# A change to a kernel

A Trainium2 kernel in raw Bass. Each change is traced through the code before it is run; then its result is given, and at the end why.

## The inputs

From the reference program:

~~~python
D_MODEL = 1024
BATCH = 1
SEQ = 256
DEPTH = 2
DEC_BATCH = 8
DEC_SEQ = 1
PAST_LEN = 1024
PAGE_SIZE = 128
N_A_LAYERS = DEPTH // 2
N_B_LAYERS = DEPTH - N_A_LAYERS
CHUNK = 128
D_SGU = 2 * D_MODEL
SGU_GROUPS = 8
SGU_GROUP_DIM = D_SGU // SGU_GROUPS
N_HEADS = 16
QK_NOPE_DIM = 128
QK_ROPE_DIM = 64
V_HEAD_DIM = 128
Q_LORA_RANK = 384
KV_LORA_RANK = 256
ROPE_THETA = 10000.0
D_FF = -(-8 * D_MODEL // (3 * 256)) * 256
ATTN_SCALE = (QK_NOPE_DIM + QK_ROPE_DIM) ** -0.5
EPS = 1e-6
Q_BLOCK = 128
kernel_name = "yoco_chunk_sgu_mla_decoder_step"
_drawn_inputs = setup_inputs
def setup_inputs(seed: int = 0) -> dict:
    key = jax.random.key(seed)
    ks = jax.random.split(key, 26)
    f32 = jnp.float32
    def w(k, shape, fan_in):
        return jax.random.normal(k, shape, f32) * fan_in ** -0.5
    def gain(k, shape):
        return 1.0 + 0.05 * jax.random.normal(k, shape, f32)
    n_pages = PAST_LEN // PAGE_SIZE
    n_used = DEC_BATCH * n_pages
    n_phys = n_used + max(1, n_used // 4)
    perm = jax.random.permutation(ks[3], n_phys)[:n_used]
    page_table = perm.reshape(DEC_BATCH, n_pages).astype(jnp.int32)
    return {
        "x_prompt": jax.random.normal(ks[0], (BATCH, SEQ, D_MODEL), f32),
        "x_sample": jax.random.normal(ks[1], (DEC_BATCH, DEC_SEQ, D_MODEL), f32),
        "cache_kv_latent": jax.random.normal(ks[2], (n_phys, PAGE_SIZE, KV_LORA_RANK), f32),
        "cache_k_rope": jax.random.normal(ks[4], (n_phys, PAGE_SIZE, QK_ROPE_DIM), f32),
        "page_table": page_table,
        "norm_mix": gain(ks[5], (DEPTH, D_MODEL)),
        "sgu_w_in": w(ks[6], (N_A_LAYERS, D_MODEL, 2 * D_SGU), D_MODEL),
        "sgu_v_norm": gain(ks[7], (N_A_LAYERS, D_SGU)),
        "sgu_w_s": 0.5 * w(ks[8], (N_A_LAYERS, SGU_GROUPS, CHUNK, CHUNK), CHUNK),
        "sgu_b_s": 1.0 + 0.1 * jax.random.normal(ks[9], (N_A_LAYERS, SGU_GROUPS, CHUNK), f32),
        "sgu_w_out": w(ks[10], (N_A_LAYERS, D_SGU, D_MODEL), D_SGU),
        "norm_ffn": gain(ks[11], (DEPTH, D_MODEL)),
        "ffn_w_in": w(ks[12], (DEPTH, D_MODEL, 2 * D_FF), D_MODEL),
        "ffn_w_out": w(ks[13], (DEPTH, D_FF, D_MODEL), D_FF),
        "kv_norm": gain(ks[14], (D_MODEL,)),
        "w_dkv": w(ks[15], (D_MODEL, KV_LORA_RANK + QK_ROPE_DIM), D_MODEL),
        "kv_latent_norm": gain(ks[16], (KV_LORA_RANK,)),
        "w_uk": w(ks[17], (KV_LORA_RANK, N_HEADS, QK_NOPE_DIM), KV_LORA_RANK),
        "w_uv": w(ks[18], (KV_LORA_RANK, N_HEADS, V_HEAD_DIM), KV_LORA_RANK),
        "w_dq": w(ks[19], (N_B_LAYERS, D_MODEL, Q_LORA_RANK), D_MODEL),
        "q_norm": gain(ks[20], (N_B_LAYERS, Q_LORA_RANK)),
        "w_uq": w(ks[21], (N_B_LAYERS, Q_LORA_RANK, N_HEADS * (QK_NOPE_DIM + QK_ROPE_DIM)), Q_LORA_RANK),
        "w_o": w(ks[22], (N_B_LAYERS, N_HEADS * V_HEAD_DIM, D_MODEL), N_HEADS * V_HEAD_DIM),
        "final_norm": gain(ks[23], (D_MODEL,)),
    }
def setup_inputs(seed=0):
    import zlib
    import numpy as np
    out = dict(_drawn_inputs(seed))
    spreads = {}
    factors = {'q_norm': 8.0}
    for name, (base, spread) in spreads.items():
        noise = np.random.default_rng([zlib.crc32(name.encode()), seed]).standard_normal(out[name].shape)
        drawn = base * np.exp(spread * noise) if base else spread * noise
        out[name] = __import__('jax').numpy.asarray(drawn.astype(out[name].dtype))
    for name, factor in factors.items():
        out[name] = (out[name] * factor).astype(out[name].dtype)
    return out
~~~

## The kernel

This version passes the check below. Parts that the changes do not touch are left out, as marked.

~~~python
from contextlib import ExitStack
import numpy as np
import concourse.bass as bass
from concourse import mybir
F32 = mybir.dt.float32
F32R = mybir.dt.float32r
I32 = mybir.dt.int32
ACT = mybir.ActivationFunctionType
ALU = mybir.AluOpType
AX = mybir.AxisListType.X
P = 128
D = 1024
NP_, NS = 256, 8
T = NP_ + NS
KD = D // P
# ... lines 16 to 25 left out
KQ = QR // P
# ... lines 27 to 35 left out
BLK = 8
SLAB = BLK * P
RING = 4
AHEAD = 3
# ... lines 40 to 42 left out
STAGES = {}
_s = _n = 0
for _name, _chunks, _slabs in (("v", KS, KS), ("u", KS, KS), ("so", KD, 2 * KD), ("fi0", 0, 2 * KF),
                               ("fo0", KD, FO * KD), ("dq", KQ, KQ), ("kv", 3, 3), ("qa", 0, 3 * PAIRS * KQ // BLK), ("pr", 0, PAIRS),
                               ("wo", KD, 2 * KD), ("fi1", 0, 2 * KF), ("fo1", KD, FO * KD)):
    STAGES[_name] = (_s, _n)
    _s += _slabs
    _n += _chunks
SLABS = _s
NORMS = [("mix0", D, KD), ("v", DS, KS), ("ffn0", D, KD), ("mix1", D, KD), ("q", QR, KQ), ("lat", LAT, KL),
         ("ffn1", D, KD), ("final", D, KD)]
NQ = {name: q for q, (name, _, _) in enumerate(NORMS)}
# ... lines 55 to 60 stand in the diff
            eng.wait_ge(sem, c + k * i)
    else:
        eng.wait_ge(sem, i * k + c if k else c)
def build(nc, xT, w_stream, w_uv, gains, v_gain, lat_gain, q_gain, wsT, ws00_in, bs, cosT, sinT, w_ukT, pages, table,
          y_out, c_out, kr_out, v_out):
    with ExitStack() as ctx:
        def sb(name, shape, dt=F32, c=ctx):
            return c.enter_context(nc.sbuf_tensor(name, shape, dt))
        def sem(name):
            return ctx.enter_context(nc.semaphore(name))
        ps = ctx.enter_context(nc.psum_tensor("ps", [P, 8, 512], F32))
        raw = sb("raw", [P, RING, SLAB])
        whi = sb("whi", [P, RING, SLAB], F32R)
        wlo = sb("wlo", [P, RING, SLAB], F32R)
        h = sb("h", [P, KD, T])
        xhi = sb("xhi", [P, KD, T], F32R)
        xlo = sb("xlo", [P, KD, T], F32R)
        ident = sb("ident", [P, P])
        ones = sb("ones", [P, P])
# ... lines 80 to 86 left out
        gn = sb("gn", [P, 6, KD, 1])
# ... lines 88 to 91 left out
        G = {"mix0": 0, "mix1": 1, "ffn0": 2, "ffn1": 3, "kv": 4, "final": 5}
# ... lines 93 to 142 left out
        def parts(x):
            x = x.rearrange("p a b -> p (a b)")
            return (x[:, 0:3 * T].rearrange("p (a b) -> p a b", a=3),
                    x[:, 0:2 * NP_].rearrange("p (a b) -> p a b", a=2),
                    x[:, 3 * T:3 * T + 6 * P].rearrange("p (a b) -> p a b", a=2),
                    x[:, 3 * T + 6 * P:3 * T + 6 * P + 2 * NP_].rearrange("p (a b) -> p a b", a=2))
        cqhi, vhi, pthi, khi = parts(xhi[:])
        cqlo, vlo, ptlo, klo = parts(xlo[:])
# ... lines 151 to 169 left out
        lw = room(NS, 4 * H).rearrange("p (j h) -> p j h", j=4)
        l4, ll, rr, wn, mn, nsn = (room(NS, H) for _ in range(6))
        wt = room(NS, P).rearrange("p (j h) -> p j h", j=4)
        wnd = room(NS, NS * H).rearrange("p (s h) -> p s h", s=NS)
        nst = room(NS, NS * H).rearrange("p (s h) -> p s h", s=NS)
        cNs = room(NS, LAT)
        selw = room(P, NS * H).rearrange("p (s h) -> p s h", s=NS)
        ols = room(P, KL * H * NS).rearrange("p (c h s) -> p c h s", c=KL, h=H)
# ... lines 178 to 184 stand in the diff
        pages_ready = [sem(f"pages_ready{r}") for r in range(BUFS)]
        v_saved, ckr_saved, y_saved = map(sem, ("v_saved", "ckr_saved", "y_saved"))
        const_done, wsm_done = map(sem, ("const_done", "wsm_done"))
        hi_ready, lo_ready, slab_used = map(sem, ("hi_ready", "lo_ready", "slab_used"))
        psum_read = sem("psum_read")
        sq_done, acc_done, sum_done, root_done, norm_step, rms_ready = map(
            sem, ("sq_done", "acc_done", "sum_done", "root_done", "norm_step", "rms_ready"))
        xhi_done, xlo_done = map(sem, ("xhi_done", "xlo_done"))
        gelu_done, wshi_done, wslo_done, vsr_done, vs_done, vt_done, vthi_done, vtlo_done = map(
            sem, ("gelu_done", "wshi_done", "wslo_done", "vsr_done", "vs_done", "vt_done", "vthi_done", "vtlo_done"))
        mix_done, mixr_done, mbs_done, gt_done, ghi_done, glo_done = map(
            sem, ("mix_done", "mixr_done", "mbs_done", "gt_done", "ghi_done", "glo_done"))
        mbc_done, gsc_done, usc_done = map(sem, ("mbc_done", "gsc_done", "usc_done"))
        silu_done, act_done, ahi_done, alo_done = map(sem, ("silu_done", "act_done", "ahi_done", "alo_done"))
        swap_done, cqr_done, lat_done, cqs_done, cqhi_done, cqlo_done, krs_done, krsin_done, krswap_done, krsum_done, kr_done, krz_done, krhi_done, krlo_done = map(
            sem, ("swap_done", "cqr_done", "lat_done", "cqs_done", "cqhi_done", "cqlo_done", "krs_done", "krsin_done", "krswap_done", "krsum_done", "kr_done", "krz_done", "krhi_done",
                  "krlo_done"))
        gqs_done, c_done, ct_done, cthi_done, ctlo_done, zero_done = map(
            sem, ("gqs_done", "c_done", "ct_done", "cthi_done", "ctlo_done", "zero_done"))
        q_done, qnhi_done, qlow_done, rope_cos, rope_sin, rope_swap, qr_done, qrhi_done, qrlo_done = map(
            sem, ("q_done", "qnhi_done", "qlow_done", "rope_cos", "rope_sin", "rope_swap", "qr_done", "qrhi_done", "qrlo_done"))
        qns_done, qrs_done, qsr_done, ql_done, qla_done, qlb_done, qlt_done, qsla_done, qslb_done = map(
            sem, ("qns_done", "qrs_done", "qsr_done", "ql_done", "qla_done", "qlb_done", "qlt_done", "qsla_done",
                  "qslb_done"))
        k_done, khi_done, klo_done, vhi_done, vlo_done = map(
            sem, ("k_done", "khi_done", "klo_done", "vhi_done", "vlo_done"))
        sc_done, max_done, nm_done, exp_done, ri_done, pn_done, pt_done, pthi_done, ptlo_done = map(
            sem, ("sc_done", "max_done", "nm_done", "exp_done", "ri_done", "pn_done", "pt_done", "pthi_done", "ptlo_done"))
        pv_done, ohi_done, olo_done = map(sem, ("pv_done", "ohi_done", "olo_done"))
        ssc_done, snm_done, sexp_done, spt_done, ptc_done, spv_done, os_done = map(
            sem, ("ssc_done", "snm_done", "sexp_done", "spt_done", "ptc_done", "spv_done", "os_done"))
        new_done, nst_done, nsn_done, cns_done, wz_done, mn_done, dd_done, ww_done, sum_step, wt_done = map(
            sem, ("new_done", "nst_done", "nsn_done", "cns_done", "wz_done", "mn_done", "dd_done", "ww_done",
                  "sum_step", "wt_done"))
        wnd_done, wtt_done, selw_done, ol_done, olc_done, olt_done, ols_done, uvs_done, ov_done, ovt_done, ohis_done, olos_done = map(
# ... lines 220 to 226 stand in the diff
        WO_S = STAGES["wo"][0]
        MID = (0, 2, 3, 4, 6, 7, None, None)
        END = (1, None, None, 5, None, None, None, None)
        JOIN = 5
        def wait_query(e, x):
            if (KQ * x + KQ - 1) % BLK == BLK - 1:
                e.wait_ge(slab_used, QA_S + (KQ * x + KQ) // BLK)
            else:
                e.wait_ge(q_done, x + 1 - (x + 1) // BLK)
        def kr_ready(e):
            e.wait_ge(kr_done, 1)
        def turned_bank(p):
            return ps[:, 5 if p % 2 else 3, 0:T]
        def key_views(bank):
            return ps[:, bank, :].rearrange("p (b k) -> p b k", b=2)
# ... lines 242 to 257 stand in the diff
            sp.dma_start(wsraw[:], wsT).then_inc(sgu_in, 16)
            sp.dma_start(bsb[:].rearrange("p g t -> p (g t)"), bs).then_inc(sgu_in, 16)
            sp.dma_start(ws00[:].rearrange("p g o -> p (g o)"), ws00_in).then_inc(sgu_in, 16)
            sp.dma_start(cosb[:], cosT).then_inc(rope_in, 16)
            sp.dma_start(sinb[:], sinT).then_inc(rope_in, 16)
            sp.dma_start(gl[:].rearrange("p k o -> p (k o)"), lat_gain).then_inc(rope_in, 16)
            sp.dma_start(gq[:].rearrange("p k o -> p (k o)"), q_gain).then_inc(rope_in, 16)
            sp.dma_start(tab[:], table).then_inc(tab_in, 16)
            def load_page(s, g):
                at = sp.value_load(tab[0:1, s * PAGES + g:s * PAGES + g + 1], min_val=0, max_val=PHYS - 1)
                sp.dma_start(pg[:, s % BUFS, g, :], pages[at]).then_inc(pages_ready[s % BUFS], 16)
# ... lines 269 to 271 left out
            f0 = STAGES["fi0"][0]
            for c in range(RING, f0 + 2 * RING):
                load(c)
            sp.wait_ge(tab_in, 16)
            sp.wait_ge(slab_used, f0)
# ... lines 277 to 282 left out
            sp.wait_ge(slab_used, QA_S)
            sp.dma_start(ukT, w_ukT).then_inc(uk_in, 16)
            for c in range(QA_S + 2 * RING, PR_S + 6):
                load(c)
            sp.wait_ge(ql_done, 2)
            load_pages(2)
            load(PR_S + 6)
            for s in range(3, NS):
                sp.wait_ge(spv_done, s - 2)
# ... lines 292 to 294 left out
            sp.wait_ge(spv_done, NS - 2)
            sp.dma_start(uvraw, w_uv).then_inc(uv_in, 16)
            for c in range(PR_S + 9, SLABS):
                load(c)
            for m in range(0, KD, 2):
                sp.wait_ge(y_done, m + 2)
                sp.dma_start(y_out[:, m:m + 2, :], h[:, m:m + 2, :]).then_inc(y_saved, 16)
            sp.wait_ge(y_saved, 16 * KD // 2)
        @block.gpsimd
        def _(pool):
            def splits(first, last):
                def one(c, i=0, k=0):
                    wait(pool, hi_ready, c + 1, i, k)
                    pool.tensor_tensor(wlo[:, c % RING, :], raw[:, c % RING, :], whi[:, c % RING, :].bitcast(F32),
                                       ALU.subtract).then_inc(lo_ready, 1)
                n = (last - first) // RING
                if n > 1:
                    with pool.Fori(0, n) as i:
                        for c in range(RING):
                            one(first + c, i, RING)
                    first += n * RING
                for c in range(first, last):
                    one(c)
            pool.memset(ones[:], 1.0).then_inc(const_done, 1)
            pool.memset(eps[:], EPS).then_inc(const_done, 1)
            pool.memset(one[:], 1.0).then_inc(const_done, 1)
            pool.memset(ident[:], 0.0).then_inc(const_done, 1)
            pool.memset(mask[:], 0.0).then_inc(const_done, 1)
            pool.memset(off_diag[:], 0.0).then_inc(const_done, 1)
            pool.memset(on_diag[:], 1.0).then_inc(const_done, 1)
            pool.memset(strips[:], 0.0).then_inc(const_done, 1)
            pool.wait_ge(const_done, 8)
            pool.affine_select(out=ident[:], in_=ident[:], compare_op=ALU.not_equal, fill=1.0, base=0,
                               pattern=[[-1, P]], channel_multiplier=1).then_inc(const_done, 1)
# ... lines 329 to 340 stand in the diff
                pool.affine_select(out=on_diag[:], in_=on_diag[:], compare_op=ALU.is_ge, fill=0.0, base=0,
                                   pattern=[[-sign, NS], [0, H]], channel_multiplier=sign).then_inc(const_done, 1)
                pool.wait_ge(const_done, 13 if sign == 1 else 15)
            for j in range(4):
# ... lines 345 to 357 stand in the diff
            splits(STAGES["dq"][0] + AHEAD, QA_S + 2 * RING)
            pool.wait_ge(ct_done, 1)
            pool.dma_start(c_out, cT[:]).then_inc(ckr_saved, 16)
            kr_ready(pool)
            pool.dma_start(kr_out, kr[0:ROPE, :]).then_inc(ckr_saved, 16)
            splits(QA_S + 2 * RING, SLABS)
            pool.wait_ge(v_saved, 16)
            pool.wait_ge(ckr_saved, 32)
        @block.scalar
        def _(act):
            def split(c, i=0, k=0):
                if isinstance(i, int) and c + k * i >= SLABS:
                    return
                wait(act, raw_ready[c % RING], 16 * (c // RING + 1), i, 16 * k // RING)
                wait(act, slab_used, c - RING + 1, i, k)
                act.activation(whi[:, c % RING, :], raw[:, c % RING, :], ACT.Copy).then_inc(hi_ready, 1)
            def square(q, m, src, i=0, k=0):
                wait(act, acc_done, ACC0[q] + (max(m - 1, 0) if isinstance(i, int) else m - 1), i, k)
                act.activation(sq[:, m % 2, :], src, ACT.Square).then_inc(sq_done, 1)
            tables = iter(range(2 * len(NORMS) + 1))
            def table(function):
                at = next(tables)
                act.activation(idle[:, at:at + 1], one[:], function)
            def root(name, then=None):
                q = NQ[name]
                act.wait_ge(sum_done, q + 1)
                wait(act, rms_ready, q)
                act.activation(yr[:], ps[:, 4, 0:T], ACT.Abs_reciprocal_sqrt, bias=eps[:, 0:1],
                               scale=1.0 / NORMS[q][1]).then_inc(root_done, 1)
                if then:
                    table(then)
            def prepare(name, m, i=0, k=0):
# ... lines 390 to 392 left out
                    gained(name, at)
                else:
                    act.wait_ge(sq_done, SQ0[NQ[name]] + m + 1)
                    act.activation(h[:, at, :], h[:, at, :], ACT.Copy, scale=gn[:, G[name], at, :]).then_inc(hg_done, 1)
            def gained(name, at):
                act.activation(xhi[:, at, :], h[:, at, :], ACT.Copy,
                               scale=gn[:, G[name], at, :]).then_inc(xhi_done, 1)
# ... lines 400 to 439 stand in the diff
                if not isinstance(i, int) or u_ > 1:
                    vt_hi(u_ - 2, i)
            for u_ in range(4):
                v_chunk(u_, 0)
            with act.Fori(1, KS // 4) as i:
                for u_ in range(4):
                    v_chunk(u_, i)
            for u_ in range(KS - 2, KS):
                vt_hi(u_, 0)
            def gelu_u(u_, i):
                wait(act, psum_read, KS + u_ + 1, i, 4)
                wait(act, gt_done, u_ - 3, i, 4)
                act.activation(u[:, u_ % 4, :], tt[:, u_ % 2, :], ACT.Gelu_apprx_tanh).then_inc(gelu_done, 1)
            gelu_u(0, 0)
            q = NQ["v"]
            table(ACT.Abs_reciprocal_sqrt)
            act.wait_ge(sum_done, q + 1)
            act.activation(yv[:], ps[:, 4, 0:NS + 2], ACT.Abs_reciprocal_sqrt, bias=eps[:, 0:1], scale=1.0 / DS).then_inc(root_done, 1)
            split(KS + 1 + AHEAD)
            def mixing_high(half):
                for c in range(2):
                    act.activation(wshi[:, c, 4 * half:4 * half + 4], wsraw[:, 4 * half:4 * half + 4], ACT.Copy,
                                   scale=Rv[:, NS + c:NS + c + 1]).then_inc(wshi_done, 1)
# ... lines 463 to 465 left out
            table(ACT.Gelu_apprx_tanh)
            gelu_u(1, 0)
            split(KS + 2 + AHEAD)
            mixing_high(1)
            gelu_u(2, 0)
            def u_chunk(u_, i, ahead=True):
# ... lines 472 to 475 left out
                act.activation(ghi[:, i * 4 + u_, :], ps[:, 4 + u_ % 4, 0:T], ACT.Copy).then_inc(ghi_done, 1)
# ... lines 477 to 494 left out
            def ffn_in(layer):
                s0, n0 = STAGES[f"fi{layer}"]
                A0 = KF * layer
                def pair(w, i):
# ... lines 499 to 504 left out
                    act.activation(ahi[:, i * 2 + w, :], ps[:, (n0 + 2 * w + 1) % BANKS, 0:T],
                                   ACT.Copy).then_inc(ahi_done, 1)
# ... lines 507 to 532 left out
            for d in range(KQ):
                act.wait_ge(cqs_done, d + 1)
                act.activation(cqhi[:, d, :], ps[:, d, 0:T], ACT.Copy, scale=gq[:, d, :]).then_inc(cqhi_done, 1)
# ... lines 536 to 545 left out
            def queries(p, done):
                done = splits_up_to(QA_S + KQ * 3 * p // BLK + AHEAD + 1, done)
                for e in range(2):
                    x = 3 * p + 1 + e
                    done = splits_up_to(QA_S + KQ * x // BLK + AHEAD + 1, done)
# ... lines 551 to 554 left out
            done = queries(0, QA_S + AHEAD)
# ... lines 556 to 562 left out
            done = queries(1, done)
            table(ACT.Exp)
            for g in range(1, PAIRS // 2):
                turned_queries(2 * g - 2)
                turned_queries(2 * g - 1)
                done = queries(2 * g, done)
# ... lines 569 to 572 left out
                done = queries(2 * g + 1, done)
# ... lines 574 to 600 left out
            def sample_turned(s):
                act.wait_ge(spt_done, s + 1)
                act.wait_ge(spv_done, s)
                act.activation(pT, key_views(6)[:, :, 0:P], ACT.Copy).then_inc(ptc_done, 1)
            def sample_out(s):
                act.wait_ge(spv_done, s + 1)
                act.activation(os_[:, s, :], ps[:, 7, 0:LAT], ACT.Copy).then_inc(os_done, 1)
            keys_high(0)
            act.wait_ge(ql_done, 1)
            act.activation(qlt[:, 0:2, :], key_views(6), ACT.Copy).then_inc(qla_done, 1)
            for p in range(PAIRS):
                exponentials(p, 0)
                if p == 0:
                    act.wait_ge(qlt_done, 1)
                    act.activation(qsl[:, 0].rearrange("p s (g j) -> p s g j", j=4),
                                   ps[:, 6, :].rearrange("p (g j s) -> p s g j", g=4, j=4)[:, 0:NS],
                                   ACT.Copy).then_inc(qsla_done, 1)
# ... lines 618 to 620 left out
                if p == PAIRS - 1:
                    act.wait_ge(uvs_done, 1)
                    act.activation(ov, ps[:, 6, :], ACT.Copy).then_inc(ov_done, 1)
# ... lines 624 to 626 left out
                if p == JOIN + 1:
                    act.wait_ge(ol_done, 1)
                    act.activation(olt, ps[:, 7, :], ACT.Copy).then_inc(olc_done, 1)
# ... lines 630 to 635 left out
                else:
                    act.wait_ge(ovt_done, 1)
                    act.activation(ohi[:, :, NP_:T], ps[:, 4, :].rearrange("p (h s) -> p h s", h=H)[:, :, 0:NS],
                                   ACT.Copy).then_inc(ohis_done, 1)
# ... lines 640 to 655 left out
        def _(dve):
            def lo_of(out, full, hi):
                return dve.tensor_tensor(out, full, hi.bitcast(F32), ALU.subtract)
# ... lines 659 to 672 left out
            def refined(q, square, y, R):
                dve.wait_ge(root_done, q + 1)
                n = NORMS[q][1]
                dve.scalar_tensor_tensor(out=square, in0=square, scalar=n * EPS, in1=y, op0=ALU.add,
                                         op1=ALU.mult).then_inc(norm_step, 1)
                dve.wait_ge(norm_step, STEPS * q + 1)
                dve.scalar_tensor_tensor(out=square, in0=square, scalar=-0.5 / n, in1=y, op0=ALU.mult,
                                         op1=ALU.mult).then_inc(norm_step, 1)
                dve.wait_ge(norm_step, STEPS * q + 2)
                dve.scalar_tensor_tensor(out=R, in0=square, scalar=1.5, in1=y, op0=ALU.add,
                                         op1=ALU.mult).then_inc(rms_ready, 1)
                dve.wait_ge(rms_ready, q + 1)
            def scaled(out, n, R, i=0, k=0, src=None):
                return dve.tensor_tensor(out, ps[:, n % BANKS, 0:T], R[:], ALU.mult).then_inc(psum_read, 1)
# ... lines 687 to 689 left out
                if name != "final":
                    gained(name, m, at, i, k)
            def gained(name, m, at, i=0, k=0):
                per = 2 if name == "mix1" else 1
                for z, (gain, hi, lo) in enumerate(((name, xhi, xlo), ("kv", x2hi, x2lo))[:per]):
                    wait(dve, xhi_done, X0[name] + per * m + z + 1, i, per * k)
                    dve.scalar_tensor_tensor(out=lo[:, at, :], in0=h[:, at, :], scalar=gn[:, G[gain], at, :],
                                             in1=hi[:, at, :].bitcast(F32), op0=ALU.mult,
# ... lines 698 to 716 stand in the diff
            def vt_lo(u_, i):
                at = i * 4 + u_
                wait(dve, vthi_done, u_ + 1, i, 4)
                lo_of(vtlo[:, at].rearrange("p a b -> p (a b)"), ps[:, 6 + u_ % 2, 0:NP_],
                      vthi[:, at].rearrange("p a b -> p (a b)")).then_inc(vtlo_done, 1)
            def v_chunk(u_, i):
                wait(dve, slab_used, u_ + 1, i, 4)
                wait(dve, gelu_done, u_ - 1, i, 4)
                scaled(tt[:, u_ % 2, :], u_, Ra)
                if not isinstance(i, int) or u_ > 0:
                    add_square(NQ["v"], u_ - 1, i, 4)
                if not isinstance(i, int) or u_ > 1:
# ... lines 729 to 735 left out
            def scaled_u(u_, i):
                wait(dve, slab_used, KS + u_ + 1, i, 4)
# ... lines 738 to 744 left out
            def mixing_low(half):
                g = slice(4 * half, 4 * half + 4)
                for c in range(2):
                    dve.wait_ge(wshi_done, 2 * half + c + 1)
                    dve.scalar_tensor_tensor(out=wslo[:, c, g], in0=wsraw[:, g], scalar=Rv[:, NS + c:NS + c + 1],
                                             in1=wshi[:, c, g].bitcast(F32), op0=ALU.mult,
                                             op1=ALU.subtract).then_inc(wslo_done, 1)
# ... lines 752 to 754 left out
            dve.tensor_tensor(vs[:], vsr[:], Rv[:, 0:NS].unsqueeze(1).broadcast_to([P, KS, NS]),
                              ALU.mult).then_inc(vs_done, 1)
            dve.wait_ge(vs_done, 1)
            dve.tensor_tensor(vs[:], vs[:], gv[:].broadcast_to([P, KS, NS]), ALU.mult).then_inc(vs_done, 1)
            dve.wait_ge(vs_done, 2)
            by_group = lambda x: x.rearrange("p (g a) s -> p g (a s)", g=GROUPS)
            dve.tensor_tensor(by_group(mbs[:]), by_group(vs[:]), ws00[:].broadcast_to([P, GROUPS, 2 * NS]),
                              ALU.mult).then_inc(mbs_done, 1)
# ... lines 763 to 767 left out
            def gate(u_, i):
# ... lines 769 to 771 left out
                dve.tensor_copy(ps[:, bank, NP_:T], mbs[:, at, :]).then_inc(mbc_done, 1)
                mixed = ps[:, bank, 0:NP_].rearrange("p (a t) -> p a t", a=2)
                dve.scalar_tensor_tensor(out=mixed, in0=mixed, scalar=gv[:, at, :],
                                         in1=bsb[:, i * 2 + u_ // 2, :].unsqueeze(1).broadcast_to([P, 2, P]),
                                         op0=ALU.mult, op1=ALU.add).then_inc(mixr_done, 1)
# ... lines 777 to 779 left out
                dve.tensor_tensor(ps[:, bank, 0:T], ps[:, bank, 0:T], u[:, u_ % 4, :], ALU.mult).then_inc(gt_done, 1)
            def u_chunk(u_, i, ahead=True):
# ... lines 782 to 786 left out
                lo_of(glo[:, at, :], ps[:, 4 + u_ % 4, 0:T], ghi[:, at, :]).then_inc(glo_done, 1)
# ... lines 788 to 796 left out
            def residual(stage, name, per):
                s0, n0 = STAGES[stage]
                def chunk(m, i, k):
                    at = i * k + m if k else m
                    wait(dve, slab_used, s0 + per * (m + 1), i, per * k)
# ... lines 802 to 806 left out
            def ffn_in(layer):
                s0, n0 = STAGES[f"fi{layer}"]
                A0 = KF * layer
                def pair(w, i):
                    g = ps[:, (n0 + 2 * w) % BANKS, 0:T]
                    up = ps[:, (n0 + 2 * w + 1) % BANKS, 0:T]
                    wait(dve, slab_used, s0 + 2 * w + 1, i, 4)
                    dve.tensor_tensor(g, g, Ra[:], ALU.mult).then_inc(gsc_done, 1)
                    wait(dve, slab_used, s0 + 2 * w + 2, i, 4)
                    dve.tensor_tensor(up, up, Ra[:], ALU.mult).then_inc(usc_done, 1)
# ... lines 817 to 995 left out
            def differences():
# ... lines 997 to 1009 left out
                dve.tensor_tensor(dd[:, 0:4, :], mn.unsqueeze(1).broadcast_to([NS, 4, H]), maxima,
                                  ALU.subtract).then_inc(dd_done, 1)
                dve.tensor_tensor(dd[:, 4, :], mn, nsn, ALU.subtract).then_inc(dd_done, 1)
            def weights():
                dve.wait_ge(ww_done, 1)
                dve.tensor_tensor(lw, sums, ww[:, 0:4, :], ALU.mult).then_inc(sum_step, 1)
# ... lines 1016 to 1023 left out
                dve.tensor_tensor(wt[:, :, 0:H], ww[:, 0:4, :], rr.unsqueeze(1).broadcast_to([NS, 4, H]),
                                  ALU.mult).then_inc(wt_done, 1)
                dve.tensor_tensor(wn, ww[:, 4, :], rr, ALU.mult).then_inc(sum_step, 1)
                dve.wait_ge(sum_step, 5)
                dve.tensor_tensor(wnd, on_diag[:], wn.unsqueeze(1).broadcast_to([NS, NS, H]), ALU.mult).then_inc(wnd_done, 1)
            def spread():
                dve.wait_ge(wtt_done, 1)
                dve.tensor_tensor(selw, strips[:].unsqueeze(1).broadcast_to([P, NS, H]),
                                  ps[:, 5, 3 * P:3 * P + NS].unsqueeze(2).broadcast_to([P, NS, H]),
                                  ALU.mult).then_inc(selw_done, 1)
            for p in range(PAIRS):
# ... lines 1035 to 1053 left out
                else:
                    dve.wait_ge(ohis_done, 1)
                    lo_of(olo[:, :, NP_:T], ps[:, 4, :].rearrange("p (h s) -> p h s", h=H)[:, :, 0:NS],
                          ohi[:, :, NP_:T]).then_inc(olos_done, 1)
# ... lines 1058 to 1070 left out
            for m in range(0, KD, 2):
                dve.wait_ge(hg_done, m + 2)
                dve.tensor_tensor(h[:, m:m + 2, :], h[:, m:m + 2, :], Ra[:].unsqueeze(1).broadcast_to([P, 2, T]),
                                  ALU.mult).then_inc(y_done, 2)
        @block.tensor
        def _(pe):
# ... lines 1077 to 1080 left out
            def main(c, n, blocks, rhs, i=0, ks=0, kn=0, ready=None, part=None, bank_free=True, bank=None):
                if bank_free and (not part or part[0] == 0):
                    wait(pe, psum_read, n - BANKS + 1, i, kn)
                out = ps[:, n % BANKS if bank is None else bank, 0:T]
                for b in range(*part or (blocks,)):
                    s, j = c + b // BLK, b % BLK
                    if j == 0:
                        wait(pe, lo_ready, s + 1, i, ks)
                    if ready:
                        ready(b)
                    w = slice(j * P, j * P + P)
                    last = passes(out, whi[:, s % RING, w], wlo[:, s % RING, w], *rhs(b), b == 0, b == blocks - 1)
                    if j == BLK - 1 or b == blocks - 1:
                        last.then_inc(slab_used, 1)
            def norm_sum(name):
                q = NQ[name]
                wait(pe, rms_ready, q)
                pe.wait_ge(acc_done, ACC0[q] + NORMS[q][2])
                pe.matmul(ps[:, 4, 0:T], ones[:], total[:], start=True, stop=True).then_inc(sum_done, 1)
            x_of = lambda b: (xhi[:, b, :], xlo[:, b, :])
            def x_ready(name, per=1, off=0):
                return lambda b: pe.wait_ge(xlo_done, X0[name] + per * b + off + 1)
            def turn_v(u_, i):
                wait(pe, gelu_done, u_ + 1, i, 4)
                wait(pe, vtlo_done, u_ - 1, i, 4)
# ... lines 1106 to 1111 stand in the diff
                pe.wait_ge(xlo_done, b + 1)
# ... lines 1113 to 1118 stand in the diff
            pe.wait_ge(lo_ready, 1)
            for b in range(KD // 2, KD):
                pe.wait_ge(xlo_done, b + 1)
# ... lines 1122 to 1132 stand in the diff
                for u_ in range(4):
                    main(u_, u_, KD, x_of, i, 4, 4)
                    turn_v(u_ - 2, i)
            def mix(u_, i):
                wait(pe, glo_done, u_ - 3, i, 4)
                g = i * 2 + u_ // 2
                at = i * 4 + u_
                for c in range(2):
# ... lines 1141 to 1143 left out
            main(KS, KS, KD, x_of)
# ... lines 1145 to 1149 left out
            pe.matmul(ps[:, 4, 0:NS], ones[:], total[:, NP_:T], start=True, stop=True)
            for c in range(2):
                last = pe.matmul(ps[:, 4, NS + c:NS + c + 1], total[:, c * P:c * P + P], ones[:, 0:1], start=True, stop=True)
            last.then_inc(sum_done, 1)
            main(KS + 1, KS + 1, KD, x_of)
            main(KS + 2, KS + 2, KD, x_of)
            def u_chunk(u_, i):
                main(KS + u_ + 3, KS + u_ + 3, KD, x_of, i, 4, 4)
                if isinstance(i, int) and u_ == 0:
                    pe.wait_ge(vtlo_done, KS)
                    pe.wait_ge(wslo_done, 2)
                if isinstance(i, int) and u_ == KS // 2:
# ... lines 1162 to 1209 left out
            for e in range(3):
                main(s0 + e, n0 + e, KD, lambda b: (x2hi[:, b, :], x2lo[:, b, :]),
                     ready=x_ready("mix1", 2, 1) if e == 0 else None, bank_free=False, bank=(6, 7, 3)[e])
                if e == 0:
                    norm_sum("q")
            def query_chunk(p, z):
# ... lines 1216 to 1222 left out
                for b in range(KQ):
                    at = KQ * x + b
                    s, j = QA_S + at // BLK, at % BLK
                    if j == 0:
                        pe.wait_ge(lo_ready, s + 1)
# ... lines 1228 to 1232 left out
                    if j == BLK - 1:
                        last.then_inc(slab_used, 1)
# ... lines 1235 to 1474 left out
            pe.matmul(ps[:, 4, 0:T], ones[:], sq[:, (KD - 1) % 2, :], start=False, stop=True).then_inc(sum_done, 1)
# ... lines 1476 to 1482 left out
def kernel(**inputs):
# ... lines 1484 to 1489 left out
    def ffn(layer):
        w = x["ffn_w_in"][layer]
        both = np.stack([_slabs(w[:, :FF], 1), _slabs(w[:, FF:], 1)], axis=1)
        return [both.reshape(-1, P, SLAB), _slabs(x["ffn_w_out"][layer], FO)]
    parts += ffn(0)
    parts.append(_slabs(x["w_dq"][0], 1))
    parts.append(_slabs(np.concatenate([x["w_dkv"], x["w_dkv"][:, LAT:]], axis=1), 1))
    w_uq = x["w_uq"][0].reshape(KQ, P, H, NOPE + ROPE)
    blocks = []
    for p in range(PAIRS):
        a, b = 2 * p, 2 * p + 1
        blocks.append(np.concatenate([w_uq[:, :, a, NOPE:], w_uq[:, :, b, NOPE:]], axis=-1))
        blocks += [w_uq[:, :, a, :NOPE], w_uq[:, :, b, :NOPE]]
    parts.append(np.concatenate(blocks).reshape(-1, BLK, P, P).transpose(0, 2, 1, 3).reshape(-1, P, SLAB))
    uk, uv = (x[w].reshape(KL, P, H, P).transpose(2, 0, 1, 3) for w in ("w_uk", "w_uv"))
    for p in range(PAIRS):
        a, b = 2 * p, 2 * p + 1
        slab = np.concatenate([uk[a], uk[b], np.stack([uv[a, 0], uv[b, 0], uv[a, 1], uv[b, 1]])])
        parts.append(slab.transpose(1, 0, 2).reshape(1, P, SLAB))
    parts.append(_slabs(x["w_o"][0], 2))
    parts += ffn(1)
    w_stream = np.concatenate(parts, axis=0)
    assert w_stream.shape[0] == SLABS
    rows = lambda g: np.ascontiguousarray(g.reshape(-1, P).T)
    gains = np.stack([x["norm_mix"][0], x["norm_mix"][1], x["norm_ffn"][0], x["norm_ffn"][1], x["kv_norm"],
                      x["final_norm"]])
    pos = np.concatenate([np.arange(NP_, dtype=f32), np.full(NS, PAST, f32)])
    inv = (THETA ** (-np.arange(0, ROPE, 2) / ROPE)).astype(f32)
# ... lines 1518 to 1524 stand in the diff
        "v_gain": rows(x["sgu_v_norm"][0]),
        "lat_gain": rows(x["kv_latent_norm"]),
        "q_gain": rows(x["q_norm"][0]),
        "wsT": x["sgu_w_s"][0].transpose(2, 0, 1),
        "ws00_in": np.broadcast_to(x["sgu_w_s"][0][:, 0, 0], (P, GROUPS)),
        "bs": np.broadcast_to(x["sgu_b_s"][0].reshape(-1), (P, GROUPS * P)),
        "cosT": np.concatenate([cos] * 4),
        "sinT": np.concatenate([sin, -sin] * 2),
        "w_ukT": x["w_uk"].transpose(2, 1, 0),
        "pages": np.concatenate(
            [x["cache_kv_latent"].reshape(PHYS, P, KL, P).transpose(0, 3, 2, 1).reshape(PHYS, P, LAT),
             x["cache_k_rope"].reshape(PHYS, 2, P // 2, ROPE).transpose(0, 1, 3, 2).reshape(PHYS, P, ROPE),
             x["cache_kv_latent"]], axis=-1),
        "table": x["page_table"].reshape(1, NS * PAGES),
    }
    arrays = {k: np.ascontiguousarray(a) for k, a in arrays.items()}
# ... lines 1541 to 1546 left out
    def tokens(a):
        return np.ascontiguousarray(a.transpose(2, 1, 0).reshape(a.shape[2], -1))
    y, c, v = tokens(r["y_out"]), tokens(r["c_out"]), tokens(r["v_out"])
    krot = np.ascontiguousarray(r["kr_out"].T)
    return (y[:NP_][None], y[NP_:][:, None], c[:NP_][None], krot[:NP_][None], c[NP_:][:, None], krot[NP_:][:, None],
            v[None, :, None])
~~~

## The check

Each version is built for the chip and then run in the instruction-level simulator with its race detector on. The run must end, and the outputs must be finite and agree with the reference within bounds. A version can fail by a data race, a semaphore race, a deadlock, NaN or inf, wrong values, a read of memory that it has not written, or a refusal by the build. The simulator fills memory that was never written with NaN and refuses most reads of bytes that still belong to an earlier tile.

## Change 1, to the kernel above

~~~diff
--- before.py
+++ after.py
@@ -55,6 +55,7 @@
 ACC0 = [sum(n for _, _, n in NORMS[:q]) for q in range(len(NORMS))]
 SQ0 = [sum(n for _, _, n in NORMS[:q]) for q in range(len(NORMS))]
 STEPS = 2
+WARM = 12
 def wait(eng, sem, c, i=0, k=0):
     if isinstance(i, int):
         if c + k * i > 0:
@@ -178,7 +179,7 @@
         ov = room(P, 4 * P)
         olt = room(P, 2 * LAT)
         raw_ready = [sem(f"raw_ready{r}") for r in range(RING)]
-        raw_first, hi_first, lo_first, xg_done = map(sem, ("raw_first", "hi_first", "lo_first", "xg_done"))
+        raw_first, hi_first, lo_first, xg_done, xga_done = map(sem, ("raw_first", "hi_first", "lo_first", "xg_done", "xga_done"))
         h_in = [sem(f"h_in{q}") for q in range(KD // 2)]
         gains_in, sgu_in, rope_in, uk_in, uv_in, tab_in = map(
             sem, ("gains_in", "sgu_in", "rope_in", "uk_in", "uv_in", "tab_in"))
@@ -220,7 +221,8 @@
             sem, ("wnd_done", "wtt_done", "selw_done", "ol_done", "olc_done", "olt_done", "ols_done", "uvs_done", "ov_done", "ovt_done",
                   "ohis_done", "olos_done"))
         y_done, hg_done = map(sem, ("y_done", "hg_done"))
-        XB = (6, 7, 4)
+        XB = (6, 7, 4, 5)
+        LATER = 11
         X0 = {"mix0": 0, "ffn0": KD, "mix1": 2 * KD, "ffn1": 4 * KD}
         QA_S, QA_N = STAGES["qa"]
         PR_S = STAGES["pr"][0]
@@ -242,16 +244,14 @@
         block = ctx.enter_context(nc.Block())
         @block.sync
         def _(sp):
-            xk = xT.rearrange("(k p) t -> p k t", p=P)
             def load(c, i=0, k=0):
                 wait(sp, lo_ready, c - RING + 1, i, k)
                 sp.dma_start(raw[:, c % RING, :], w_stream[i * k + c if k else c]).then_inc(raw_ready[c % RING], 16)
-            sp.dma_start(gn[:].rearrange("p g k o -> p (g k o)"), gains).then_inc(gains_in, 16)
             sp.dma_start(raw[:, 0, 0:SLAB // 2], w_stream[0][:, 0:SLAB // 2]).then_inc(raw_first, 16)
-            sp.dma_start(h[:, 0:2, :], xk[:, 0:2, :]).then_inc(h_in[0], 16)
-            sp.dma_start(raw[:, 0, SLAB // 2:SLAB], w_stream[0][:, SLAB // 2:SLAB]).then_inc(raw_ready[0], 16)
-            for q in range(1, KD // 2):
-                sp.dma_start(h[:, 2 * q:2 * q + 2, :], xk[:, 2 * q:2 * q + 2, :]).then_inc(h_in[q], 16)
+            for q in range(KD // 2):
+                sp.dma_start(h[:, 2 * q:2 * q + 2, :], xT[:, 2 * q:2 * q + 2, :]).then_inc(h_in[q], 16)
+                if q == 2:
+                    sp.dma_start(raw[:, 0, SLAB // 2:SLAB], w_stream[0][:, SLAB // 2:SLAB]).then_inc(raw_ready[0], 16)
             for c in range(1, RING):
                 load(c)
             sp.dma_start(gv[:].rearrange("p k o -> p (k o)"), v_gain).then_inc(sgu_in, 16)
@@ -329,12 +329,6 @@
             for at in (0, 2 * P):
                 pool.affine_select(out=mask[:, at:at + P], in_=mask[:, at:at + P], compare_op=ALU.is_ge, fill=NEG,
                                    base=0, pattern=[[-1, P]], channel_multiplier=1).then_inc(const_done, 1)
-            pool.wait_ge(hi_first, 1)
-            pool.tensor_tensor(wlo[:, 0, 0:SLAB // 2], raw[:, 0, 0:SLAB // 2], whi[:, 0, 0:SLAB // 2].bitcast(F32),
-                               ALU.subtract).then_inc(lo_first, 1)
-            pool.wait_ge(hi_ready, 1)
-            pool.tensor_tensor(wlo[:, 0, SLAB // 2:SLAB], raw[:, 0, SLAB // 2:SLAB],
-                               whi[:, 0, SLAB // 2:SLAB].bitcast(F32), ALU.subtract).then_inc(lo_ready, 1)
             for sign in (1, -1):
                 pool.affine_select(out=off_diag[:], in_=off_diag[:], compare_op=ALU.is_ge, fill=NEG, base=0,
                                    pattern=[[-sign, NS], [0, H]], channel_multiplier=sign).then_inc(const_done, 1)
@@ -345,13 +339,18 @@
                 pool.affine_select(out=strips[:], in_=strips[:], compare_op=ALU.not_equal, fill=1.0, base=-32 * j,
                                    pattern=[[-1, H]], channel_multiplier=1).then_inc(const_done, 1)
                 pool.wait_ge(const_done, 16 + j)
-            splits(1, AHEAD)
+            for c in range(2):
+                for half, (ready, done) in enumerate(((hi_first, lo_first), (hi_ready, lo_ready))):
+                    w = slice(half * SLAB // 2, (half + 1) * SLAB // 2)
+                    pool.wait_ge(ready, c + 1)
+                    pool.tensor_tensor(wlo[:, c, w], raw[:, c, w], whi[:, c, w].bitcast(F32), ALU.subtract).then_inc(done, 1)
+            splits(2, LATER)
             for z in range(4):
                 pool.tensor_copy(swap[:, 32 * z:32 * z + 32], ident[:, 32 * (z ^ 1):32 * (z ^ 1) + 32]).then_inc(swap_done, 1)
             pool.wait_ge(sgu_in, 64)
             pool.affine_select(out=wsraw[:], in_=wsraw[:], compare_op=ALU.is_ge, fill=0.0, base=0,
                                pattern=[[0, GROUPS], [1, P]], channel_multiplier=-1).then_inc(wsm_done, 1)
-            splits(AHEAD, STAGES["so"][0] + AHEAD)
+            splits(LATER, STAGES["so"][0] + AHEAD)
             pool.wait_ge(vs_done, 2)
             pool.dma_start(v_out, vs[:]).then_inc(v_saved, 16)
             splits(STAGES["so"][0] + AHEAD, STAGES["dq"][0] + AHEAD)
@@ -400,40 +399,55 @@
                 if name == "mix1":
                     act.activation(x2hi[:, at, :], h[:, at, :], ACT.Copy,
                                    scale=gn[:, G["kv"], at, :]).then_inc(xhi_done, 1)
+            act.dma_start(gn[:].rearrange("p g k o -> p (g k o)"), gains).then_inc(gains_in, 16)
             act.wait_ge(const_done, 4)
             table(ACT.Abs_reciprocal_sqrt)
             act.wait_ge(gains_in, 16)
+            def first_scaled(m):
+                act.wait_ge(h_in[m // 2], 16)
+                act.activation(ps[:, XB[m % 4], 0:T], h[:, m, :], ACT.Copy, scale=gn[:, G["mix0"], m, :]).then_inc(xga_done, 1)
             def first_high(m):
-                act.wait_ge(xg_done, m + 1)
-                act.activation(xhi[:, m, :], ps[:, XB[m % 3], 0:T], ACT.Copy).then_inc(xhi_done, 1)
-            act.wait_ge(raw_first, 16)
-            act.activation(whi[:, 0, 0:SLAB // 2], raw[:, 0, 0:SLAB // 2], ACT.Copy).then_inc(hi_first, 1)
+                if m in (1, 3):
+                    act.wait_ge(xga_done, m // 2 + 1)
+                else:
+                    act.wait_ge(xg_done, (1, 0, 2, 0, 3, 4, 5, 6)[m])
+                act.activation(xhi[:, m, :], ps[:, XB[m % 4], 0:T], ACT.Copy).then_inc(xhi_done, 1)
+            def first_split(c, half, ready, done):
+                act.wait_ge(ready, 16)
+                w = slice(half * SLAB // 2, (half + 1) * SLAB // 2)
+                act.activation(whi[:, c, w], raw[:, c, w], ACT.Copy).then_inc(done, 1)
+            first_split(0, 0, raw_first, hi_first)
+            first_scaled(1)
             first_high(0)
             first_high(1)
-            act.wait_ge(raw_ready[0], 16)
-            act.activation(whi[:, 0, SLAB // 2:SLAB], raw[:, 0, SLAB // 2:SLAB], ACT.Copy).then_inc(hi_ready, 1)
-            for m in range(2, KD):
+            first_scaled(3)
+            first_high(2)
+            first_high(3)
+            first_split(0, 1, raw_ready[0], hi_ready)
+            for m in range(4, KD):
                 first_high(m)
-                if m == 4:
-                    split(1)
+            first_split(1, 0, raw_ready[1], hi_first)
+            first_split(1, 1, raw_ready[1], hi_ready)
             for m in range(KD):
                 act.wait_ge(h_in[m // 2], 16)
                 square(NQ["mix0"], m, h[:, m, :])
                 if m in (1, 5):
                     split(2 + m // 4)
-            root("mix0")
             split(AHEAD + 1)
-            table(ACT.Gelu_apprx_tanh)
+            root("mix0", ACT.Gelu_apprx_tanh)
             def vt_hi(u_, i):
                 wait(act, vt_done, u_ + 1, i, 4)
                 act.activation(vthi[:, i * 4 + u_].rearrange("p a b -> p (a b)"), ps[:, 6 + u_ % 2, 0:NP_],
                                ACT.Copy).then_inc(vthi_done, 1)
             def v_chunk(u_, i):
-                if not isinstance(i, int) or u_:
+                late = isinstance(i, int) and u_ == 1
+                if not late and (not isinstance(i, int) or u_):
                     split(u_ + AHEAD + 1, i, 4)
                 wait(act, psum_read, u_ + 1, i, 4)
                 wait(act, vt_done, u_ - 3, i, 4)
                 act.activation(v[:, u_ % 4, :], tt[:, u_ % 2, :], ACT.Gelu_apprx_tanh).then_inc(gelu_done, 1)
+                if late:
+                    split(u_ + AHEAD + 1)
                 wait(act, gelu_done, u_ + 1, i, 4)
                 act.activation(vsr[:, i * 4 + u_, :], v[:, u_ % 4, NP_:T], ACT.Copy).then_inc(vsr_done, 1)
                 square(NQ["v"], u_, v[:, u_ % 4, :], i, 4)
@@ -698,19 +712,25 @@
                                              op1=ALU.subtract).then_inc(xlo_done, 1)
             dve.memset(ps[:, 5:8, T:512], 0.0).then_inc(zero_done, 1)
             dve.wait_ge(gains_in, 16)
+            def first_scaled(m):
+                dve.wait_ge(h_in[m // 2], 16)
+                if m > 3:
+                    dve.wait_ge(xlo_done, m - 3)
+                dve.tensor_scalar(ps[:, XB[m % 4], 0:T], h[:, m, :], gn[:, G["mix0"], m, :], None,
+                                  ALU.mult).then_inc(xg_done, 1)
             def first_low(m):
                 dve.wait_ge(xhi_done, m + 1)
-                lo_of(xlo[:, m, :], ps[:, XB[m % 3], 0:T], xhi[:, m, :]).then_inc(xlo_done, 1)
-            for m in range(KD):
-                if m % 2 == 0:
-                    dve.wait_ge(h_in[m // 2], 16)
-                if m > 2:
-                    dve.wait_ge(xlo_done, m - 2)
-                dve.tensor_scalar(ps[:, XB[m % 3], 0:T], h[:, m, :], gn[:, G["mix0"], m, :], None,
-                                  ALU.mult).then_inc(xg_done, 1)
-                if m:
-                    first_low(m - 1)
+                lo_of(xlo[:, m, :], ps[:, XB[m % 4], 0:T], xhi[:, m, :]).then_inc(xlo_done, 1)
+            first_scaled(0)
+            first_low(0)
+            first_scaled(2)
+            first_low(1)
+            for m in range(4, KD):
+                first_scaled(m)
+                first_low(m - 2)
+            first_low(KD - 2)
             first_low(KD - 1)
+            dve.wait_ge(xlo_done, KD)
             for m in range(KD):
                 add_square(NQ["mix0"], m)
             inverse_root("mix0", Ra)
@@ -1106,6 +1126,11 @@
                 for c in range(2):
                     last = pe.transpose(ps[:, 6 + u_ % 2, c * P:c * P + P], v[:, u_ % 4, c * P:c * P + P], ident[:])
                 last.then_inc(vt_done, 1)
+            def busy(times):
+                for _ in range(times):
+                    pe.matmul(ps[:, 3, 0:P], ones[:], ones[:], start=True, stop=True)
+            pe.wait_ge(const_done, 1)
+            busy(WARM)
             pe.wait_ge(const_done, 9)
             pe.wait_ge(hi_first, 1)
             for b in range(KD // 2):
@@ -1113,6 +1138,7 @@
                 w = slice(b * P, b * P + P)
                 pe.matmul(ps[:, 0, 0:T], whi[:, 0, w], xhi[:, b, :], start=b == 0, stop=False)
                 pe.matmul(ps[:, 0, 0:T], whi[:, 0, w], xlo[:, b, :], start=False, stop=False)
+                busy(2 if b < 3 else 0)
             pe.wait_ge(lo_first, 1)
             for b in range(KD // 2):
                 pe.matmul(ps[:, 0, 0:T], wlo[:, 0, b * P:b * P + P], xhi[:, b, :], start=False, stop=False)
@@ -1122,11 +1148,25 @@
                 w = slice(b * P, b * P + P)
                 last = passes(ps[:, 0, 0:T], whi[:, 0, w], wlo[:, 0, w], *x_of(b), False, b == KD - 1)
             last.then_inc(slab_used, 1)
-            main(1, 1, KD, x_of)
-            main(2, 2, KD, x_of, part=(0, KD // 2))
-            norm_sum("mix0")
-            main(2, 2, KD, x_of, part=(KD // 2, KD))
-            main(3, 3, KD, x_of)
+            def high_first(c, before=None):
+                if before:
+                    norm_sum(before)
+                halves = ((hi_first, lo_first), (hi_ready, lo_ready))
+                for half, (ready, _) in enumerate(halves):
+                    pe.wait_ge(*((ready, 2) if c == 1 else (hi_ready, c + 1)))
+                    for b in range(4 * half, 4 * half + 4):
+                        w = slice(b * P, b * P + P)
+                        pe.matmul(ps[:, c, 0:T], whi[:, c, w], xhi[:, b, :], start=b == 0, stop=False)
+                        pe.matmul(ps[:, c, 0:T], whi[:, c, w], xlo[:, b, :], start=False, stop=False)
+                for half, (_, ready) in enumerate(halves):
+                    pe.wait_ge(*((ready, 2) if c == 1 else (lo_ready, c + 1)))
+                    for b in range(4 * half, 4 * half + 4):
+                        last = pe.matmul(ps[:, c, 0:T], wlo[:, c, b * P:b * P + P], xhi[:, b, :], start=False,
+                                         stop=b == KD - 1)
+                last.then_inc(slab_used, 1)
+            high_first(1)
+            high_first(2)
+            high_first(3, "mix0")
             for u_ in range(2):
                 turn_v(u_, 0)
             with pe.Fori(1, KS // 4) as i:
@@ -1518,7 +1558,8 @@
     angle = (pos[None, :] * inv[:, None]).astype(f32)
     cos, sin = np.cos(angle).astype(f32), np.sin(angle).astype(f32)
     arrays = {
-        "xT": np.concatenate([x["x_prompt"].reshape(NP_, D), x["x_sample"].reshape(NS, D)]).T,
+        "xT": np.concatenate([x["x_prompt"].reshape(NP_, D), x["x_sample"].reshape(NS, D)]).T.reshape(KD, P, T).transpose(
+            1, 0, 2),
         "w_stream": w_stream,
         "w_uv": x["w_uv"].reshape(KL, P, H, P).transpose(1, 2, 0, 3).reshape(P, H * KL, P),
         "gains": gains.reshape(6, KD, P).transpose(2, 0, 1).reshape(P, 6 * KD),
~~~

### Trace

1. The hunks, in the diff's order.
 - `WARM = 12`: a Python constant.
 - `xga_done`: one more semaphore.
 - `XB = (6, 7, 4, 5)`: PSUM bank 5 joins the first normalisation. `LATER = 11` is a slab index.
 - sync: `gains` leaves this queue, `xT` is indexed directly, and the second half of slab 0 moves behind `h_in[2]`.
 - gpsimd: the slab 0 subtracts move after the constants, slab 1 is done in halves (`hi_first`/`lo_first`, `hi_ready`/`lo_ready`), and the split ranges change.
 - scalar: the `gains` DMA, `first_scaled(1)` and `first_scaled(3)` into banks 7 and 5, slab 1 in halves, `split(4)` before `root`, and `split(5)` after a Gelu.
 - vector: `first_scaled` for m = 0, 2, 4..7 only, a new order of `first_low`, and a wait for `xlo_done` 8.
 - tensor: `busy` into bank 3, and `high_first` replaces `main` for chunks 1 to 3.
 - host: `xT` becomes [P, KD, T].

2. Layout of `xT`. The host array is `[D, T]` reshaped to `(KD, P, T)` and transposed to `(P, KD, T)`. The old view was `"(k p) t -> p k t"`, which has the same element order. `xT[:, 2 * q:2 * q + 2, :]` matches `h[:, 2 * q:2 * q + 2, :]`. This closes.

3. Gains. `act.dma_start(gn...)` increments `gains_in` by 16, and both ACT and DVE wait for 16. The Trainium skill (DMA page) allows a plain DMA issued from ACT and says that all data has landed at the full 16. The read of `gn` in `first_scaled` stands after both waits.

4. Do the counts of the first normalisation fit? DVE's `xg_done` increments come in the order m = 0, 2, 4, 5, 6, 7, which gives 1..6. ACT's table `(1, 0, 2, 0, 3, 4, 5, 6)` agrees. For m = 1 and 3, `xga_done` must reach 1 and 2, incremented by `first_scaled(1)` and `first_scaled(3)`. ACT issues each before the matching `first_high`.

5. Run by hand.
 - ACT: slab 0 first half; scaled 1 to bank 7; high 0 (needs `xg_done` 1), `xhi_done` 1; high 1, `xhi_done` 2; scaled 3 to bank 5; high 2 (needs `xg_done` 2); high 3, `xhi_done` 4.
 - DVE: scaled 0 to bank 6; low 0 after `xhi_done` 1; scaled 2 to bank 4; low 1 from bank 7 after `xhi_done` 2; m = 4: scaled to bank 6 after `xlo_done` 1, then low 2; m = 5: scaled to bank 7 after `xlo_done` 2, then low 3; m = 6: bank 4 after 3; m = 7: bank 5 after 4; then lows 6 and 7.
 
 Each `xlo_done` value follows both readers of the bank being reused, since `first_low` itself waits for `xhi_done`. No cycle appears.

6. Do ACT and DVE ever meet in a bank in this sequence? High m and low m of one bank are ordered by `xhi_done`, and scaled and high by `xg_done`. ACT's bank 5 write of m = 3 precedes DVE's low 3 through `xhi_done` 4. One other access remains: `dve.memset(ps[:, 5:8, T:512], 0.0).then_inc(zero_done, 1)`, which touches banks 5, 6 and 7. `first_scaled(3)` comes after `first_high(0)`, whose wait on `xg_done` 1 follows the memset on DVE's FIFO. `first_scaled(1)` into bank 7 has only `const_done`, `gains_in`, `raw_first` and `h_in[0]` before it, and none of these comes from DVE. This pair has no semaphore order.

7. How serious is step 6? The columns are disjoint: 264..511 against 0..263. No byte is shared, so no value can be lost by ordering alone. A bank conflict needs both accesses at the same time. The memset covers 3 × 248 = 744 elements; at one per cycle of 0.96 GHz that is about 0.8 us. It stands before DVE's wait on `gains_in`; whether DVE does other work before it lies in left-out lines. ACT's write needs three DMAs to have landed, and the Trainium skill (DMA page) gives a DMA a fixed cost of about 2 us. On the printed lines the accesses are more than a microsecond apart. A detector that demands a semaphore per bank would still object, so this stays an open risk.

8. Slab halves. `hi_first` goes to 1 then 2 on ACT, and `hi_ready` to 1 then 2. Pool waits for `c + 1` on each for c = 0, 1 and produces `lo_first` 1, 2 and `lo_ready` 1, 2. `splits(2, 11)` has n = 2, so it covers slabs 2..9 in the loop and slab 10 after it. `splits(11, 35)` has n = 6, slabs 11..34, with KS = 16. Slots `c % RING` stay right because each trip advances by RING.

9. Ring reuse. `load(5)` waits for `lo_ready` 2, after Pool has read both halves of slab 1. ACT's `split(5)` waits for `slab_used` 2 and `raw_ready[1]` 32. `first_split(1, ...)` waits for 16 of `raw_ready[1]`, and `load(5)` cannot add to it before `lo_ready` 2, which follows those waits. This closes.

10. Could Pool's longer `splits(2, LATER)` block `swap` or `wsm_done` into a cycle? Slab 10 needs ACT's `split(10)`, in `v_chunk` for chunk 6. That needs v-stage progress and `lo_ready` up to 10. `mixing_high`, which uses the masked `wsraw`, comes after all v chunks. SP issues the `sgu_in` DMAs before its load loop. No cycle.

11. Tensor. `busy` reads `ones`, the first Pool memset, after `const_done` 1; all of these increments come from Pool's FIFO queue. It writes bank 3 with `start=True, stop=True`; bank 0's open group is in another bank, so by the PSUM page its bits are untouched. `high_first(3)` later starts bank 3 afresh, after every `busy` on the same queue.

12. `high_first`. Each chunk has 8 `whi` × (`xhi`, `xlo`) pairs and 8 `wlo` × `xhi` products: start at b = 0 of the first loop only, stop at b = 7 of the last. The sums are complete. Chunk 1 waits for `hi_first` and `hi_ready` 2, then `lo_first` and `lo_ready` 2; chunks 2 and 3 wait for `c + 1`. `xlo_done` 8 was waited for in chunk 0. `slab_used` reaches 4. The dropped `psum_read` wait had a threshold below 1 if BANKS is at least 4; that constant is left out, but banks 1 to 3 have no earlier reader in the printed code.

13. Bank 4. `norm_sum("mix0")` writes it after `acc_done` 8. DVE's last read there is low 6; `dve.wait_ge(xlo_done, KD)` precedes the `add_square` calls. ACT's high 6 precedes low 6. Ordered.

14. ACT around `root`. `split(4)` needs `slab_used` 1 and `raw_ready[0]` 32; chunk 0 needs nothing later from ACT. The sum needs chunk 2 (splits 1 and 2) and the squares, both earlier on ACT. `split(5)` after the Gelu of chunk 1 needs `slab_used` 2. The wait on `gelu_done` follows it, and `split(6)` comes in chunk 2. In the loop `late` is False. PE's turns 0 and 1 need only the first two Gelus. No cycle.

15. Weighing. Values, counts and ring order hold. The one riskiest access is ACT's `first_scaled(1)` into bank 7 beside DVE's memset of that bank's other columns; only time separates them, through the waits on `gains_in` and `h_in[0]`. With no shared byte and a wide gap, a pass is the likelier forecast, with a reported bank conflict as the main alternative.

Verdict before the run: it passes the check (chance of passing: 60 in 100).

### Result

The version failed with a data race.

~~~text
PsumBankConflict: PSUM bank conflict (core 0): Activation WRITE(ps) and the earlier DVE WRITE(ps) both use PSUM bank 7, partitions 0-31, and nothing orders them: the earlier instruction is DVE instruction #1 and engine Activation is only synchronized with DVE instructions through #0.
Prior Instruction I-3001 : DVE Memset out=[dt.float32@ps_set+2824:[[4096, 128], [512, 3], [1, 248]]] mode=Const constant=0  update:S[zero_done]++1
Current Instruction I-1637 : ACT Activation wait:S[h_in0]>=16 out=[dt.float32@ps_set+3584:[[4096, 128], [1, 264]]] in=[dt.float32@h_set+264:[[2112, 128], [1, 264]], 0, dt.float32@gn_set+1:[[48, 128], [1, 1]], 0] func=ActivationFunctionType.Copy  update:S[xga_done]++1
~~~

## Trying a fix

Steps 6 and 7 found this access and left it open: the ACT write with `xga_done` is `first_scaled(1)`, the DVE Memset is `zero_done`, and both use bank 7. The message shows that disjoint columns and elapsed time do not count as order. ACT must wait for `zero_done` before that write.

~~~diff
--- before.py
+++ after.py
@@ -418,4 +418,5 @@
                 act.activation(whi[:, c, w], raw[:, c, w], ACT.Copy).then_inc(done, 1)
             first_split(0, 0, raw_first, hi_first)
+            act.wait_ge(zero_done, 1)
             first_scaled(1)
             first_high(0)
~~~

The new wait orders the memset of banks 5 to 7 before ACT's write of bank 7, and through ACT's queue before its write of bank 5. The message shows the memset without a wait of its own, so no cycle is expected. The remaining bank pairs close through `xhi_done`, `xg_done` and `xlo_done`. Risks are another increment of `zero_done` in a left-out line and a second fault that this one hid; a pass is likelier. Chance of passing: 83 in 100.

The patched version passed the check.

The pass bears out the one missing order: `act.wait_ge(zero_done, 1)` puts the memset before ACT's bank 7 write. The patch cures the fault, and ACT still scales m = 1 and m = 3. It adds only the order of the memset before ACT's work from `first_scaled(1)` on. The printed lines show no second place to mend, and the patched version was not run on a chip.

## Why change 1 failed

Between two engines, PSUM order is owed per bank and quadrant, not per byte, as the Trainium skill's PSUM page advises. Before the change, ACT's printed work on these banks began with `first_high`, after `xg_done`, which DVE increments after the memset on its own queue. Moving m = 1 to ACT bypassed that.

On a chip, the PSUM page says two engines in one bank and quadrant at once raise `PSUM_COLLISION`, even at disjoint columns. The failing code leaves the overlap possible. Whether the DMAs' latency would usually keep the accesses apart is not run.

The trace in hindsight. Step 6 found the exact pair and wrote "This pair has no semaphore order". Step 7 then excused it: "A bank conflict needs both accesses at the same time", with the accesses "more than a microsecond apart". It let elapsed time stand in for order. The stated check runs with a race detector, and step 7 itself named a detector that demands a semaphore per bank. The printed waits before `first_scaled(1)` were therefore enough to forecast the failure. Step 15 repeated the same weighing.

Step 7 also wrote that "no value can be lost by ordering alone", because no byte is shared. That does not hold for two unordered accesses that may meet: ScalarE and VectorE writes that collide are mostly dropped, and disjoint columns of one bank and quadrant do not keep them from colliding.

Step 5's "No cycle appears" and its bank hand-overs agree with the printed code and with the patched version's pass. Step 6 was also right that bank 5 is ordered after the memset, through `first_high(0)`'s wait on `xg_done` 1. Step 10 asked for `lo_ready` up to 10, but `split(10)` needs it only to 7, through its wait on `slab_used` 7 and that of `load(10)`; its finding of no cycle stands.

To carry over. When a PSUM access moves to another engine, list every other engine's access to the same bank and quadrant, constant memsets of other columns included, and name the semaphore that orders each pair, directly or through a chain of waits; an estimated time gap is not an order.
